# A change to a kernel

A Trainium2 kernel in Tile for eight cores. Each change is traced through the code before it is run; then its result is given, and at the end why.

## The inputs

From the reference program:

~~~python
D_MODEL = 1024
BATCH = 1
SEQ = 256
DEPTH = 2
D_SSD = D_MODEL
SSD_HEADDIM = 64
SSD_HEADS = D_SSD // SSD_HEADDIM
SSD_GROUPS = 4
HEADS_PER_GROUP = SSD_HEADS // SSD_GROUPS
SSD_STATE = 128
CHUNK = 128
CONV_WIDTH = 3
CONV_XBC = D_SSD + 2 * SSD_GROUPS * SSD_STATE
D_SC = D_MODEL
SC_GROUPS = 16
D_MIX = D_SSD + D_SC
D_FF = ((8 * D_MODEL // 3 + 255) // 256) * 256
RMS_EPS = 1e-5
DT_MIN = 1e-3
DT_MAX = 1e-1
IN_COLS = D_SSD + CONV_XBC + 2 * SSD_HEADS + 3 * D_SC
SPLIT_POINTS = (D_SSD,
                D_SSD + CONV_XBC,
                D_SSD + CONV_XBC + SSD_HEADS,
                D_SSD + CONV_XBC + 2 * SSD_HEADS,
                D_SSD + CONV_XBC + 2 * SSD_HEADS + D_SC,
                D_SSD + CONV_XBC + 2 * SSD_HEADS + 2 * D_SC)
kernel_name = 'bidir_hybrid_ssd_shortconv_convffn'
_first_inputs = setup_float32
_narrow_inputs = setup_float32
~~~

The reference program's inputs, by name, type and shape, before any split over the cores:

~~~text
x: bfloat16 [1, 256, 1024]
w_in: bfloat16 [2, 1024, 6176]
conv_xbc_w: bfloat16 [2, 3, 2048]
conv_xbc_b: bfloat16 [2, 2048]
dt_bias_f: bfloat16 [2, 16]
dt_bias_b: bfloat16 [2, 16]
a_log_f: bfloat16 [2, 16]
a_log_b: bfloat16 [2, 16]
d_skip: bfloat16 [2, 16]
ssd_norm_w: bfloat16 [2, 1024]
sc_conv_w: bfloat16 [2, 3, 1024]
w_out: bfloat16 [2, 2048, 1024]
norm1_w: bfloat16 [2, 1024]
norm2_w: bfloat16 [2, 1024]
w_ffn_up: bfloat16 [2, 1024, 5632]
ffn_conv_w: bfloat16 [2, 3, 5632]
ffn_conv_b: bfloat16 [2, 5632]
w_ffn_down: bfloat16 [2, 2816, 1024]
final_norm_w: bfloat16 [1024]
~~~

## The kernel

This version passes the check below. Parts that the changes do not touch are left out, as marked.

~~~python
import numpy as np
import ml_dtypes
import concourse.bass as bass
import concourse.tile as tile
from concourse import mybir
F32 = mybir.dt.float32
BF = mybir.dt.bfloat16
ACT = mybir.ActivationFunctionType
OP = mybir.AluOpType
ALL8 = ("core_a", "core_b", "hbm")
L = 256
EPS = 1e-5
DFF = 2816
FC = 352
TW = (128, 128, 96)
LNEXP = "natural_log_exp_and_others"
EXPTANH = "exp_and_others"
SILU = "silu_and_others"
def input_shard_spec():
    return {
        "w_out": (None, None, ALL8),
        "w_ffn_down": (None, None, ALL8),
# ... lines 23 to 32 left out
def kernel(tc: tile.TileContext, ins: dict, outs: list) -> None:
# ... lines 34 to 45 left out
    ):
        def bank(name, dt=F32, w=512):
            return ps.tile([128, w], dt, name=name, tag="bank")
        xt = sb.tile([128, 2, 1024], BF, name="xt")
        eye = sb.tile([128, 128], BF, name="eye")
        nc.scalar.dma_start(out=eye[:], in_=eye_d[:])
        n1r = sb.tile([8, 128], BF, name="n1r")
# ... lines 53 to 57 left out
        cst = sb.tile([128, 512], BF, name="cst")
        ident = eye[:]
        upm, lom, aft, bef = [cst[:, 128 * i : 128 * i + 128] for i in range(4)]
        vr = sb.tile([8, 128], BF, name="vr")
        hr = sb.tile([2, 10], BF, name="hr")
        selt = sb.tile([128, 2, 256], BF, name="selt")
        def load_heads(eng, js):
            names = ("dt_bias_f", "dt_bias_b", "a_log_f", "a_log_b", "d_skip")
            for j in js:
                eng.dma_start(out=hr[:, 2 * j : 2 * j + 2], in_=ins[names[j]][:, :])
        load_heads(nc.gpsimd, (0, 1))
        R8 = sb.tile([8, 1216], BF, name="R8")
        nc.vector.memset(R8[:, 384:512], 0.0)
        Rb = sb.tile([128, 384], BF, name="Rb")
# ... lines 72 to 74 left out
        def bc_view(a):
            return a[:, 1024:2048].rearrange("r (j c) -> r j c", j=2)[:, :, bass.ds(bco, 128)]
        ones_b = sb.tile([128, 256], BF, name="ones_b")
        nc.vector.memset(ones_b[:], 1.0)
        eps = sb.tile([128, 1], F32, name="eps")
        nc.vector.memset(eps[:], EPS)
        nc.vector.memset(Rb[:], 0.0)
        rawBC = sb.tile([128, 2, 258], BF, name="rawBC")
        xraw = sb.tile([128, 258], BF, name="xraw")
        ucv = sb.tile([128, 258], BF, name="ucv")
        rawF = [sb.tile([128, 2, 258], BF, name=f"rawF{t}") for t in range(3)]
# ... lines 86 to 106 left out
        W = [{}, {}]
        def load(l, names, after=None):
            d = W[l]
            wi = w_in[l].rearrange("(k p) c -> p k c", p=128)
            offs = {
                "B": (sp // 2) * 128 + 2048,
                "C": (sp // 2) * 128 + 2560,
                "xs": sp * 128 + 1024,
                "z": sp * 128,
                "c": sp * 128 + 4128,
                "v": sp * 128 + 5152,
                "b": sp * 128 + 3104,
            }
            todo = []
            for name in names:
                name, _, part = name.partition(".")
                k0, k1 = map(int, part.split("-")) if part else (0, 8)
                ks = slice(k0, k1)
                if name == "dt":
                    t = sb.tile([128, 8, 32], BF, name=f"w_dt{l}")
                    todo.append((t[:], wi[:, :, 3072:3104]))
                elif name in offs:
                    t = d[name] if k0 else sb.tile([128, 8, 128], BF, name=f"w_{name}{l}")
                    todo.append((t[:, ks], wi[:, ks, bass.ds(offs[name], 128)]))
                elif name == "out":
                    t = sb.tile([128, 16, 128], BF, name=f"w_out{l}")
                    wo = ins["w_out"][l].rearrange("(k p) c -> p k c", p=128)
                    todo += [(t[:, 0:8], wo[:, 0:8]), (t[:, 8:16], wo[:, 8:16])]
                elif name in ("upg", "upu"):
                    g = int(name == "upu")
                    if "up" not in d:
                        d["up"] = sb.tile([128, 2, 8, FC], BF, name=f"w_up{l}")
                    t = d["up"]
                    wu = ins["w_ffn_up"][l].rearrange("(k p) c -> p k c", p=128)
                    todo.append((t[:, g, ks], wu[:, ks, bass.ds(sp * FC + g * DFF, FC)]))
                elif name == "dn":
                    t = sb.tile([128, 8, 3, 128], BF, name=f"w_dn{l}")
                    wd = ins["w_ffn_down"][l]
                    todo.append(
                        (
                            t[:, :, 0:2, :].rearrange("p r t c -> p r (t c)"),
                            wd.rearrange("(r f) c -> r (f c)", r=8)[:, 0 : 256 * 128].rearrange(
                                "r (p q) -> p r q", p=128
                            ),
                        )
                    )
                    todo.append((t[0:96, :, 2], wd.rearrange("(r f) c -> f r c", r=8)[256:352]))
                d[name] = t
            for dst, src in todo:
                i = nc.sync.dma_start(out=dst, in_=src)
                if after is not None:
                    tc.add_manual_dep(
                        i.ins,
                        after.ins.name,
                        mybir.DependencyInfo(mybir.DependencyClass.Sync, mybir.DependencyReason.DATA),
                        reason="weight load paced behind the exchanges",
                    )
                    after = None
        load(0, ("B",))
        load(0, ("dt",))
        load_heads(nc.sync, (2, 3, 4))
        load(0, ("C",))
        nc.sync.dma_start(out=R8[0:6, 128:384].rearrange("r (j c) -> r j c", j=2), in_=bc_view(cw))
        nc.sync.dma_start(out=Rb[0:2, 128:384].rearrange("r (j c) -> r j c", j=2), in_=bc_view(cb))
        load(0, ("xs",))
        nc.sync.dma_start(out=R8[0:6, 0:128], in_=cw[:, bass.ds(sp * 128, 128)])
        nc.sync.dma_start(out=Rb[0:2, 0:128], in_=cb[:, bass.ds(sp * 128, 128)])
        load(0, ("z",))
        nc.sync.dma_start(out=vr[0:2, :], in_=ins["ssd_norm_w"][:, :])
        nc.sync.dma_start(out=R8[0:6, 384:512], in_=ins["sc_conv_w"].rearrange("l t c -> (l t) c"))
        load(0, ("c",))
        nc.sync.dma_start(out=vr[2:4, :], in_=ins["norm2_w"][:, :])
        def ffn_taps(r0, src):
            n = src.shape[0]
            nc.sync.dma_start(
                out=R8[r0 : r0 + n, 512:1216].rearrange("r (g c) -> r g c", g=2),
                in_=src.rearrange("r (g c) -> r g c", g=2)[:, :, bass.ds(sp * FC, FC)],
            )
        ffn_taps(0, ins["ffn_conv_w"].rearrange("l t c -> (l t) c"))
        load(0, ("v",))
        ffn_taps(6, ins["ffn_conv_b"])
        load(0, ("b", "out", "upg.0-4"))
        gp = nc.gpsimd.partition_id()
        fwb = sb.tile([128, 128], BF, name="fwb")
        nc.gpsimd.dma_start(out=fwb[:], in_=ins["final_norm_w"][:].unsqueeze(0).broadcast_to([128, 128]))
        nc.gpsimd.dma_start(out=vr[4:6, :], in_=ins["norm1_w"][:, bass.ds(gp * 128, 128)])
        gpar = [sb.tile([128, 8, 2], F32, name=f"gpar{l}") for l in range(2)]
        ysc_g = [sb.tile([128, 2, 8, 128], BF, name="yscg")] * 2
        yss_g = [sb.tile([128, 8, L], BF, name="yssg")] * 2
        h_g = [sb.tile([128, 2, 8, 128], BF, name=f"hg{l}") for l in range(3)]
        hpar = [sb.tile([8, L], BF, name=f"hpar{l}") for l in range(3)]
        act_g = [
            [sb.tile([TW[t], 8, L] if t < 2 else [TW[t], 2, 8, 128], BF, name=f"actg{t}") for t in range(3)]
        ] * 2
        fin_g = [sb.tile([128, 8, 128], BF, name=f"fin_g{c}") for c in range(2)]
        fin_s = [sb.tile([128, 8, 1], F32, name=f"fin_s{c}") for c in range(2)]
        shared = [*gpar, ysc_g[0], yss_g[0], *h_g, *hpar, *act_g[0], *fin_g, *fin_s]
        with tc.collective(replica_groups=groups, shared_outs=[t[:] for t in shared], sems=40) as cc:
            semi = iter(cc.sems)
            order = tc.manual_schedule()
            order.__enter__()
            dmy = pe.tile([128, 512], F32, name="dmy")
            def warm(n):
                for _ in range(n):
                    nc.tensor.matmul(dmy[:, 0:L], ones_b[:, 0:128], ones_b[:], start=True, stop=True)
            def gather(dst, src, pat="R p f -> S p R f"):
                s = next(semi)
                n = cc.remote_dma_broadcast_einops(dst, src, remote_sem=s, repeat=pat)
                cc.wait_inc(s, n, acquire=[dst])
            mk = sb.tile([1, 16], F32, name="mk")
            mki = iter(range(16))
            def mark():
                i = next(mki)
                return nc.gpsimd.memset(mk[:, i : i + 1], 0.0)
            def gather_row(dst, src):
                gather(dst, src, "R p f -> S (R p) f")
            def sumsq(name, src, dst_par):
                sq = w2.tile([128, L], BF, name=name + "_sq", tag="sq")
                for c in range(2):
                    hs = slice(128 * c, 128 * c + 128)
                    nc.scalar.activation(sq[:, hs], src[:, hs], ACT.Square)
                p = bank(name + "_sp")
                nc.tensor.matmul(p[:, 0:L], ones_b[:, 0:128], sq[:], start=True, stop=True)
                row = w2.tile([1, L], BF, name=name + "_row", tag="row")
                i = nc.vector.tensor_copy(row[:], p[0:1, 0:L])
                gather_row(dst_par[:], row[:])
                return i
            def rstd_mm(name, par, lhs, cols=False):
                p = bank(name + "_p")
                nc.tensor.matmul(p[:, 0:L], lhs, par[:], start=True, stop=True)
                if cols:
                    for c in range(2):
                        nc.tensor.matmul(
                            p[:, L + c : L + c + 1],
                            par[:, 128 * c : 128 * c + 128],
                            ones_b[0:8, 0:1],
                            start=True,
                            stop=True,
                        )
                return p
            def rstd_act(name, p, width, n=L):
                ln = w2.tile([128, 258], F32, name=name + "_ln", tag="rln")
                nc.scalar.activation(ln[:, 0:n], p[:, 0:n], ACT.Ln, scale=1.0 / width, bias=eps[:])
                r = w2.tile([128, 258], F32, name=name + "_r", tag="rr")
                nc.scalar.activation(r[:, 0:n], ln[:, 0:n], ACT.Exp, scale=-0.5)
                return r, ln
            vp = nc.vector.partition_id()
            warm(11)
            ss = sb.tile([128, 2], F32, name="ss")
            sqx = wk.tile([128, 1024], BF, name="sqx")
            nT = sb.tile([128, 8, L], BF, name="nT")
            pts = []
            for i in range(4):
# ... lines 260 to 269 left out
                if i == 0:
                    n1p = bank("n1p", BF, 128)
                    nc.tensor.transpose(n1p[:, 0:8], n1r[:], ident[0:8, 0:8])
                    n1w = sb.tile([128, 8], F32, name="n1w")
                    nc.vector.tensor_copy(n1w[:], n1p[:, 0:8])
                    for k in range(4):
                        nc.scalar.activation(
                            nT[:, k, 0:128], pt[:, 128 * k : 128 * k + 128], ACT.Copy, scale=n1w[:, k : k + 1]
                        )
                    nc.scalar.activation(sqx[:], xt[:, 1], ACT.Square, accum_out=ss[:, 1:2])
# ... lines 280 to 287 left out
            lss = sb.tile([128, 2], F32, name="lss")
            nc.scalar.activation(lss[:], ss[:], ACT.Ln, scale=1.0 / 1024, bias=eps[:])
            rs0 = sb.tile([128, 2], F32, name="rs0")
            nc.scalar.activation(rs0[:], lss[:], ACT.Exp, scale=-0.5)
            rsh = sb.tile([128, 2, 2], BF, name="rsh")
            nc.vector.tensor_copy(rsh[:, 0], rs0[:])
            nc.vector.tensor_tensor(rsh[:, 1], rs0[:], rsh[:, 0], OP.subtract)
            cvT = sb.tile([128, 4, 6], F32, name="cvT")
            fT = sb.tile([128, 2, 3, 8], F32, name="fT")
            dg = sb.tile([128, 2, 4, 3, 128], BF, name="dg")
            dI = sb.tile([128, 2, 2, 128], BF, name="dI")
            fdg = sb.tile([128, 2, 3, 3, 128], BF, name="fdg")
            def taps(dst, specs):
                p = bank("tp", BF, 64)
                for i, s in enumerate(specs):
                    n = s.shape[1]
                    nc.tensor.transpose(p[0:n, 8 * i : 8 * i + 6], s, ident[0:6, 0:6])
                nc.vector.tensor_copy(dst, p[:, 0 : 8 * len(specs)].rearrange("p (n f) -> p n f", f=8)[:, :, 0:6])
# ... lines 306 to 320 left out
            def make_dg(l, js, eng):
                for j in js:
                    diag(eng, dg[:, l, j], cvT[:, j, 3 * l : 3 * l + 3])
            def make_dI(l, eng):
                diag(eng, dI[:, l], dsk[:, l])
            def make_fdg(l, eng, gt):
                for g, t in gt:
                    n = TW[t]
                    diag(eng, fdg[0:n, g, t, :, 0:n], fT[0:n, g, t, 3 * l : 3 * l + 3])
            FG = [(0, 0), (0, 1), (1, 0), (0, 2), (1, 1), (1, 2)]
            pf = sb.tile([128, 6], F32, name="pf")
            h = sb.tile([128, L], F32, name="h0")
            def vec_params():
                p = bank("vp", BF, 16)
                nc.tensor.transpose(p[:, 0:6], vr[0:6], ident[0:6, 0:6])
                nc.vector.tensor_copy(pf[:], p[:, 0:6])
                nc.vector.tensor_scalar(pf[:, 0:2], pf[:, 0:2], 0.5, None, OP.mult)
                taps(cvT[:, 3:4], [R8[0:6, 384:512]])
                make_dg(0, (3,), nc.gpsimd)
            def ffn_params():
                p = bank("tpf", BF, 64)
                for g in range(2):
                    for t in range(3):
                        o = 512 + FC * g
                        s = R8[:, o + t : o + 256 : 2] if t < 2 else R8[:, o + 256 : o + 352]
                        nc.tensor.transpose(p[0 : TW[t], 24 * g + 8 * t : 24 * g + 8 * t + 8], s, ident[0:8, 0:8])
                pv = p[:, 0:48].rearrange("p (g t f) -> p g t f", g=2, t=3)
                nc.vector.tensor_copy(fT[:, :, 0:2], pv[:, :, 0:2])
                nc.vector.tensor_copy(fT[0:96, :, 2], pv[0:96, :, 2])
            def residual_input():
                p = bank("xsT", BF, 256)
                for c in range(2):
                    nc.tensor.transpose(p[:, 128 * c : 128 * c + 128], xs_sl[:, c], ident)
                return p
            for l in range(2):
                w = W[l]
                def nk(k, c=None, nT=nT, l=l):
                    if l == 0:
                        return nT[:, k] if c is None else nT[:, k, 128 * c : 128 * c + 128]
                    return nT[:, :, k] if c is None else nT[:, c, k]
                def proj(p, name, w=w, c=None):
                    for k in range(8):
                        nc.tensor.matmul(p, w[name][:, k], nk(k, c), start=k == 0, stop=k == 7)
                def two(t):
                    return t[:].rearrange("p (n f) -> p n f", n=2)
# ... lines 366 to 370 left out
                def my_dt(c, pdt=pdt):
                    v = pdt[:, 32 * c : 32 * c + 32].rearrange("p (j h) -> p j h", j=2)
                    return v[:, :, bass.ds(vp * 2, 2)]
                def proj_dt(c, w=w):
                    for k in range(8):
                        nc.tensor.matmul(
                            pdt[:, 32 * c : 32 * c + 32], nk(k, c), w["dt"][:, k], start=k == 0, stop=k == 7
                        )
                if l == 0:
# ... lines 380 to 382 left out
                    for ll in range(2):
                        nc.tensor.matmul(hp[:, 10 * ll : 10 * ll + 10], selt[0:2, ll, 0:128], hr[:], start=True, stop=True)
                    pr = bank("r0p")
                    for c in range(2):
                        for i in range(2):
                            nc.tensor.matmul(
                                pr[:, 128 * c : 128 * c + 128],
                                rsh[:, i, c : c + 1].broadcast_to([128, 128]),
                                ident,
                                start=i == 0,
                                stop=i == 1,
                            )
                    rstd = w2.tile([128, 258], F32, name="rstd0", tag="rr")
                    rcol = rs0
                    rsq = w2.tile([128, L], F32, name="rsq0", tag="rsq")
                    hb = sb.tile([128, 2, 10], F32, name="hb")
                    nc.vector.tensor_copy(hb[:], hp[:, 0:20].rearrange("p (l c) -> p l c", l=2))
                    xb = wk.tile([128, 2, 4], F32, name="xb")
# ... lines 401 to 411 left out
                    nx = wk.tile([128, 2, 4], F32, name="nx")
                    nc.vector.scalar_tensor_tensor(nx[:], xb[:], -1.0, xb[:], OP.mult, OP.min)
                    nA = sb.tile([128, 2, 4], F32, name="nA")
                    nc.scalar.copy(rstd[:, 0:L], pr[:, 0:L])
                    warm(2)
                    nc.vector.tensor_tensor(rawBC[:, 0, 1:257], pB[:, 0:L], rstd[:, 0:L], OP.mult)
                    proj(pC[:, 0:L], "C")
                else:
                    proj_dt(0)
                    proj(pB[:, 0:128], "B", c=0)
                    proj_dt(1)
                    proj(pB[:, 128:L], "B", c=1)
                    pr = rstd_mm("r1", hpar[1], ones_b[0:8, 0:128], cols=True)
                    rstd, ln1 = rstd_act("r1", pr, 1024, 258)
                    rcol = rstd[:, L:258]
                    rsq = w2.tile([128, L], F32, name="rsq1", tag="rsq")
                    for c in range(2):
                        proj(pC[:, 128 * c : 128 * c + 128], "C", c=c)
                if l == 1:
                    xb = wk.tile([128, 2, 4], F32, name="xb")
# ... lines 432 to 440 left out
                    nx = wk.tile([128, 2, 4], F32, name="nx")
                    nc.vector.scalar_tensor_tensor(nx[:], xb[:], -1.0, xb[:], OP.mult, OP.min)
                ex = wk.tile([128, 2, 4], F32, name="ex")
                nc.scalar.activation(ex[:], nx[:], ACT.Exp)
                lg = wk.tile([128, 2, 4], F32, name="lg")
# ... lines 446 to 451 left out
                dt = wk.tile([128, 2, 4], F32, name="dt")
                nc.vector.scalar_tensor_tensor(dt[:], xb[:], 0.0, lg[:], OP.max, OP.add)
                av = wk.tile([128, 2, 4], BF, name="av")
                nc.vector.scalar_tensor_tensor(
                    av[:], dt[:], -1.0, nA[:, l].unsqueeze(1).broadcast_to([128, 2, 4]), OP.mult, OP.mult
                )
                aup = wk.tile([128, 2, 2, 2, 128], BF, name="aup")
                def mk_aup(g):
                    (nc.vector if g == 0 else nc.gpsimd).tensor_tensor(
                        aup[:, g],
                        (upm if g == 0 else lom).unsqueeze(1).unsqueeze(1).broadcast_to([128, 2, 2, 128]),
                        av[:, :, 2 * g : 2 * g + 2].rearrange("p c h -> p h c").unsqueeze(3).broadcast_to([128, 2, 2, 128]),
                        OP.mult,
                    )
                mk_aup(1)
                dt8 = wk.tile([128, 2, 4], F32, name="dt8")
                nc.gpsimd.tensor_scalar(dt8[:], dt[:], 0.125, None, OP.mult)
                nc.vector.tensor_tensor(rawBC[:, 1, 1:257], pC[:, 0:L], rstd[:, 0:L], OP.mult)
                if l == 0:
                    dsk = sb.tile([128, 2, 2], F32, name="dsk")
                    nc.gpsimd.tensor_scalar(dsk[:], hb[:, :, 8:10], 0.5, None, OP.mult)
                    make_dI(0, nc.gpsimd)
                tBC = wk.tile([128, 2, L], F32, name="tBC")
                BC = wk.tile([128, 2, L], BF, name="BC")
# ... lines 476 to 509 left out
                ea = wk.tile([128, 4], F32, name="ea")
                nc.scalar.activation(ea[:], pcv[1][:, L : L + 4], ACT.Exp)
                wo = wk.tile([128, 2, 2], F32, name="wo")
# ... lines 513 to 516 left out
                E = wk.tile([128, 3, 2, 2, 128], BF, name="E")
                def diag_decay(g):
                    v = bank("vd")
                    nc.tensor.matmul(v[:], aft if g == 0 else bef, aup[:, g], start=True, stop=True)
                    nc.scalar.activation(
                        E[:, g], v[:].rearrange("p (h c f) -> p h c f", h=2, c=2), ACT.Exp
                    )
                def off_decay():
                    v = bank("voff")
                    for g in range(2):
                        nc.tensor.matmul(
                            v[:, 256 * g : 256 * g + 256], ones_b[:, 0:128], aup[:, g, :, 1 - g], start=True, stop=True
                        )
                    return v
                def off_exp(v):
                    nc.scalar.activation(
                        E[:, 2].rearrange("p h c f -> p c h f"),
                        v[:].rearrange("p (c h f) -> p c h f", c=2, h=2),
                        ACT.Exp,
                    )
# ... lines 537 to 544 left out
                tx = wk.tile([128, 256], F32, name="tx")
                nc.scalar.activation(tx[:], pcx[:, 0:L], ACT.Tanh, scale=0.5)
                xk = wk.tile([128, 2, 128], BF, name="xk")
# ... lines 548 to 550 left out
                xd = wk.tile([128, 2, 2, 2, 64], BF, name="xd")
# ... lines 552 to 558 left out
                xo = wk.tile([128, 2, 2, 64], BF, name="xo")
# ... lines 560 to 574 left out
                scs = wk.tile([128, 3, 2, 128], BF, name="scs")
# ... lines 576 to 591 left out
                M = wk.tile([128, 3, 2, 2, 128], BF, name="M")
# ... lines 593 to 599 left out
                zr = wk.tile([128, L], F32, name="zr")
                nc.vector.tensor_tensor(zr[:], pz[:, 0:L], rstd[:, 0:L], OP.mult)
                tz = wk.tile([128, L], F32, name="tz")
                nc.scalar.activation(tz[:], zr[:], ACT.Tanh, scale=0.5)
                nc.vector.tensor_tensor(
                    M[:, 2], E[:, 2], scs[:, 2].unsqueeze(1).broadcast_to([128, 2, 2, 128]), OP.mult
                )
                if l == 0:
                    xs_sl = wk.tile([128, 2, 128], BF, name="xs_sl")
                    nc.gpsimd.tensor_copy(xs_sl[:], xt[:, :, bass.ds(gp * 128, 128)])
                    ffn_params()
                    make_fdg(0, nc.gpsimd, FG[1:3])
                else:
                    make_fdg(1, nc.gpsimd, FG[3:])
                sz = wk.tile([128, L], F32, name="sz")
                nc.vector.scalar_tensor_tensor(sz[:], tz[:], 1.0, zr[:], OP.add, OP.mult)
                pc = bank("pc")
                def proj_c(ks, w=w):
                    for k in ks:
                        nc.tensor.matmul(pc[:, 0:L], w["c"][:, k], nk(k), start=k == 0, stop=k == 7)
                proj_c(range(5))
                y = bank("y")
                for hh in range(2):
                    for c in range(2):
                        o = y[64 * hh : 64 * hh + 64, 128 * c : 128 * c + 128]
                        q = 1 - c
                        nc.tensor.matmul(o, xk[:, c, 64 * hh : 64 * hh + 64], dI[:, l, hh], start=True, stop=False)
                        nc.tensor.matmul(o, xd[:, 0, c, hh], M[:, 0, hh, c], start=False, stop=False)
                        nc.tensor.matmul(o, xd[:, 1, c, hh], M[:, 1, hh, c], start=False, stop=False)
                        nc.tensor.matmul(o, xo[:, q, hh], M[:, 2, hh, q], start=False, stop=True)
                y2 = wk.tile([128, L], F32, name="y2")
                nc.vector.tensor_tensor(y2[:], y[:, 0:L], sz[:], OP.mult)
                yw = wk.tile([128, L], BF, name="yw")
                nc.vector.tensor_scalar(yw[:], y2[:], pf[:, l : l + 1], None, OP.mult)
                sq = w2.tile([128, L], BF, name="gsq", tag="sq")
                nc.scalar.activation(sq[:], y2[:], ACT.Square)
                nc.scalar.preload_act_table_set(LNEXP)
                proj_c(range(5, 8))
                pv = bank("pv")
                for k in range(8):
                    if k == 5:
                        pg = bank("pg")
                        for c in range(2):
                            nc.tensor.matmul(
                                pg[:, c : c + 1], sq[:, 128 * c : 128 * c + 128], ones_b[:, 0:1], start=True, stop=True
                            )
                        gcol = w2.tile([128, 2], F32, name="gcol", tag="gcol")
                        igc = nc.vector.tensor_copy(gcol[:], pg[:, 0:2])
                        gather(gpar[l][:], gcol[:])
                        gather(yss_g[l][:], yw[:])
                        load(l, ("upg.4-6",) if l == 0 else ("upg.0-2",), igc)
                    nc.tensor.matmul(pv[:, 0:L], w["v"][:, k], nk(k), start=k == 0, stop=k == 7)
                csb = wk.tile([128, L], BF, name="csb")
                nc.vector.tensor_tensor(csb[:], pc[:, 0:L], rsq[:], OP.mult)
                nc.vector.tensor_tensor(ucv[:, 1:257], pv[:, 0:L], csb[:], OP.mult)
                pb = bank("pb")
                proj(pb[:, 0:L], "b")
                def group_rms(l=l):
                    gs = wk.tile([128, 2, 4], F32, name="gs")
                    nc.vector.tensor_reduce(
                        gs[:],
                        gpar[l][:].rearrange("p (g r) c -> p c g r", r=2),
                        axis=mybir.AxisListType.X,
                        op=OP.add,
                    )
                    gl = wk.tile([128, 8], F32, name="gl")
                    nc.scalar.activation(
                        gl[:], gs[:].rearrange("p c g -> p (c g)"), ACT.Ln, scale=1.0 / 1024, bias=eps[:]
                    )
                    gr = wk.tile([128, 8], BF, name="gr")
                    nc.scalar.activation(gr[:], gl[:], ACT.Exp, scale=-0.5)
                    return gr
                if l == 1:
                    gr = group_rms()
                pcs = bank("csc")
                for t in range(3):
                    nc.tensor.matmul(pcs[:, 0:L], dg[:, l, 3, t], ucv[:, t : t + L], start=t == 0, stop=t == 2)
                if l == 0:
                    gr = group_rms()
                    make_fdg(0, nc.scalar, FG[:1])
                bsb = wk.tile([128, L], F32, name="bsb")
                nc.vector.tensor_tensor(bsb[:], pb[:, 0:L], rstd[:, 0:L], OP.mult)
                for c in range(2):
                    ys = w2.tile([128, 128], BF, name="ys", tag="ys")
                    hs = slice(128 * c, 128 * c + 128)
                    iys = nc.vector.tensor_tensor(ys[:], pcs[:, hs], bsb[:, hs], OP.mult)
                    gather(ysc_g[l][:, c], ys[:])
                load(l, ("upg.6-8", "upu.0-2") if l == 0 else ("upg.2-6",), iys)
                if l == 0:
                    h0p = residual_input()
                rg = wk.tile([128, 4, L], BF, name="rg")
                prg = {}
                for gs in ((0,), (2, 3), (1,)):
                    p = bank("prg")
                    for i, g in enumerate(gs):
                        prg[g] = p[:, L * i : L * i + L]
                        for c in range(2):
                            nc.tensor.matmul(
                                p[:, L * i + 128 * c : L * i + 128 * c + 128],
                                gr[:, 4 * c + g : 4 * c + g + 1].broadcast_to([128, 128]),
                                ident,
                                start=True,
                                stop=True,
                            )
                    if gs[0] != 0:
                        nc.scalar.copy(
                            rg[:, gs[0] : gs[-1] + 1],
                            p[:, 0 : L * len(gs)].rearrange("p (g f) -> p g f", f=L),
                        )
                yn = wk.tile([128, 8, L], BF, name="yn")
                for g in (0, 2, 3, 1):
                    nc.vector.tensor_tensor(
                        yn[:, 2 * g : 2 * g + 2],
                        yss_g[l][:, 2 * g : 2 * g + 2],
                        (prg[0] if g == 0 else rg[:, g]).unsqueeze(1).broadcast_to([128, 2, L]),
                        OP.mult,
                    )
                if l == 0:
                    nc.vector.tensor_copy(h[:], h0p[:])
                    make_fdg(0, nc.scalar, FG[3:5])
                    make_fdg(0, nc.gpsimd, FG[5:])
                def residual(pp, h, hsc, wcol, name, dst, par, early=None):
                    h2 = sb.tile([128, L], F32, name=name)
                    for c in range(2):
                        hs = slice(128 * c, 128 * c + 128)
                        hw = w2.tile([128, 128], BF, name=name + "w", tag="hw")
                        ihw = nc.vector.scalar_tensor_tensor(
                            hw[:], pp[c][:, 0:128], pf[:, wcol : wcol + 1], hsc[:, hs], OP.mult, OP.add
                        )
                        gather(dst[:, c], hw[:])
                        nc.vector.tensor_tensor(h2[:, hs], pp[c][:, 0:128], h[:, hs], OP.add)
                    if early:
                        load(*early, ihw)
                    warm(5)
                    return h2, sumsq(name, h2, par)
                def scaled(h, wcol):
                    t = wk.tile([128, L], F32, name="hsc")
                    nc.vector.tensor_scalar(t[:], h[:], pf[:, wcol : wcol + 1], None, OP.mult)
                    return t
                hsc = scaled(h, 2 + l)
                po = [bank("po0"), bank("po1")]
                def outp(c, ks):
                    for k in ks:
                        src = yn[:, k % 8, 128 * c : 128 * c + 128] if k < 8 else ysc_g[l][:, c, k % 8]
                        nc.tensor.matmul(
                            po[c][:, 0:128], w["out"][:, k], src, start=k == 0, stop=k == (3 if c == 0 else 15)
                        )
                warm(2)
                for k in (0, 4, 6):
                    for c in range(2):
                        outp(c, range(k, k + 2))
                outp(0, range(8, 16))
                outp(0, range(2, 4))
                outp(1, range(2, 4))
                outp(1, range(8, 16))
                h, irow = residual(po, h, hsc, 2 + l, f"hm{l}", h_g[l], hpar[2 * l], (0, ("upu.2-6",)) if l == 0 else (1, ("upg.6-8",)))
                load(l, ("upu.6-8", "dn") if l == 0 else ("upu.0-4", "upu.4-8", "dn"), irow)
                if l == 0:
                    load(1, ("dt", "B"))
                    make_dI(1, nc.gpsimd)
                    make_dg(1, (1, 2, 0), nc.gpsimd)
                pu, pc2 = {}, {}
                if l == 0:
                    hsc = scaled(h, 5)
                else:
                    hp2 = wk.tile([128, 2, L], BF, name="hp2")
                    nc.vector.tensor_copy(hp2[:, 0], h[:])
                    nc.vector.tensor_tensor(hp2[:, 1], h[:], hp2[:, 0], OP.subtract)
                def up(t, g, c=None, ks=range(8), w=w, l=l):
                    n = TW[t]
                    if not c and ks[0] == 0:
                        pu[t, g] = bank("pu")
                    o = pu[t, g][0:n, 0:L] if c is None else pu[t, g][0:n, 128 * c : 128 * c + 128]
                    for k in ks:
                        lhs = w["up"][:, g, k, t:256:2] if t < 2 else w["up"][:, g, k, 256:352]
                        rhs = h_g[l][:, :, k] if c is None else h_g[l][:, c, k]
                        nc.tensor.matmul(o, lhs, rhs, start=k == 0, stop=k == 7)
                def ev(t, g):
                    n = TW[t]
                    nc.vector.tensor_tensor(
                        rawF[t][0:n, g, 1:257], pu[t, g][0:n, 0:L], r2[0:n, 0:L], OP.mult
                    )
                def conv(t, g, l=l):
                    n = TW[t]
                    pc2[t, g] = bank("cu")
                    for k in range(3):
                        nc.tensor.matmul(
                            pc2[t, g][0:n, 0:L],
                            fdg[0:n, g, t, k, 0:n],
                            rawF[t][0:n, g, k : k + L],
                            start=k == 0,
                            stop=k == 2,
                        )
                def act(t, l=l):
                    n = TW[t]
                    sg = w2.tile([128, L], F32, name="sg", tag="sg")
# ... lines 796 to 798 left out
                    for c in range(2 if t == 2 else 1):
                        hs = slice(128 * c, 128 * c + 128) if t == 2 else slice(0, L)
                        at = w2.tile([128, L], BF, name="at", tag="at2" if t == 2 else "at")
                        iat = nc.vector.scalar_tensor_tensor(
                            at[0:n, hs],
                            (pch[c][0:n, 0:128] if t == 2 else pc2[t, 1][0:n, hs]),
                            fT[0:n, 1, t, 6 + l : 7 + l],
                            sg[0:n, hs],
                            OP.add,
                            OP.mult,
                        )
                        gather(act_g[l][t][:, c] if t == 2 else act_g[l][t][:], at[0:n, hs])
                    if l == 0 and t == 2:
                        load(1, ("C.0-4",), iat)
                    if l == 0 and t == 0:
                        make_dg(1, (3,), nc.gpsimd)
                pd = []
                def down(t, c, rs=range(8), w=w, l=l, pd=pd):
                    for r in rs:
                        src = act_g[l][t][:, c, r] if t == 2 else act_g[l][t][:, r, 128 * c : 128 * c + 128]
                        wt = w["dn"][0 : TW[t], r, t]
                        lhs, rhs = (wt, src) if l == 0 else (src, wt)
                        nc.tensor.matmul(
                            pd[c][:, 0:128], lhs, rhs, start=l == 0 and t == 0 and r == 0, stop=t == 2 and r == 7
                        )
                def residual_in(c, pd=pd):
                    for i in range(2):
                        nc.tensor.matmul(
                            pd[c][:, 0:128], hp2[:, i, 128 * c : 128 * c + 128], ident, start=i == 0, stop=False
                        )
                puh, pch = [], []
                def up21(c, ks=range(8), w=w, l=l, puh=puh):
                    if ks[0] == 0:
                        puh.append(bank("puh"))
                    def mm(a, b, k, rhs):
                        nc.tensor.matmul(
                            puh[c][0:96, a:b], w["up"][:, 1, k, 256:352], rhs, start=k == 0, stop=k == 7
                        )
                    for k in ks:
                        if c == 0:
                            mm(0, 128, k, h_g[l][:, 0, k])
                        else:
                            mm(0, 126, k, h_g[l][:, 1, k, 2:128])
                    if c == 0 and ks[-1] == 7:
                        for k in range(8):
                            mm(128, 130, k, h_g[l][:, 1, k, 0:2])
                def ev21(c, puh=puh):
                    a, b = ((0, 130), (130, 256))[c]
                    nc.vector.tensor_tensor(
                        rawF[2][0:96, 1, 1 + a : 1 + b], puh[c][0:96, 0 : b - a], r2[0:96, a:b], OP.mult
                    )
                def conv21(c, pch=pch):
                    pch.append(bank("cuh"))
                    for k in range(3):
                        nc.tensor.matmul(
                            pch[c][0:96, 0:128],
                            fdg[0:96, 1, 2, k, 0:96],
                            rawF[2][0:96, 1, 128 * c + k : 128 * c + k + 128],
                            start=k == 0,
                            stop=k == 2,
                        )
                if l == 0:
                    for c in range(2):
                        up(0, 0, c)
                        up(1, 0, c)
                else:
                    for ks in (range(6), range(6, 8)):
                        for t in range(3):
                            up(t, 0, 0, ks)
                    for t in range(3):
                        up(t, 0, 1)
                pr2 = rstd_mm(f"r2{l}", hpar[2 * l], ones_b[0:8, 0:128])
                r2, _ = rstd_act(f"r2{l}", pr2, 1024)
                nc.scalar.preload_act_table_set(SILU)
                if l == 0:
                    up(2, 0)
                up(0, 1)
                for t, g in ((0, 0), (1, 0), (0, 1), (2, 0)):
                    ev(t, g)
                conv(0, 0)
                conv(1, 0)
                conv(0, 1)
                act(0)
                up(1, 1)
                ev(1, 1)
                conv(2, 0)
# ... lines 885 to 890 left out
                ev21(1)
                pd += [bank("pd0"), bank("pd1")]
                if l == 1:
                    residual_in(0)
# ... lines 895 to 897 left out
                conv21(1)
                act(2)
                nc.scalar.preload_act_table_set(LNEXP)
                for t, c in ((0, 1), (1, 0), (2, 0), (1, 1), (2, 1)):
                    down(t, c)
                if l == 0:
                    h, irow = residual(pd, h, hsc, 5, "hf0", h_g[2], hpar[1], (1, ("C.4-8",)))
                    load(1, ("xs", "z", "c", "v", "b", "out"), irow)
                    nT = h_g[2]
                    make_fdg(1, nc.gpsimd, FG[:3])
            res = xt
            ov = out[0].rearrange("(c p) d -> p c d", p=128)
            fr = wk.tile([128, 2], F32, name="fr_s")
            def fin_out(c):
                ot = w2.tile([128, 128], BF, name="ot", tag="ot")
                sqf = w2.tile([128, 128], BF, name="sqf", tag="sqf")
                fs = w2.tile([128, 1], F32, name="fs", tag="fs")
                nc.scalar.activation(sqf[:], pd[c][:, 0:128], ACT.Square, accum_out=fs[:])
                nc.vector.tensor_tensor(ot[:], pd[c][:, 0:128], fwb[:], OP.mult)
                gather(fin_s[c][:], fs[:])
                gather(fin_g[c][:], ot[:])
            def fin_rms(c):
                ft = w2.tile([128, 1], F32, name="ft", tag="ft")
                nc.vector.tensor_reduce(ft[:], fin_s[c][:, :, 0], axis=mybir.AxisListType.X, op=OP.add)
                fl = w2.tile([128, 1], F32, name="fl", tag="fl")
                nc.scalar.activation(fl[:], ft[:], ACT.Ln, scale=1.0 / 1024, bias=eps[:])
                nc.scalar.activation(fr[:, c : c + 1], fl[:], ACT.Exp, scale=-0.5)
            def fin_scale(c, n):
                g = fin_g[c][:].rearrange("p r f -> p (r f)")
                nc.vector.tensor_scalar(res[:, c, 0:n], g[:, 0:n], fr[:, c : c + 1], None, OP.mult)
                if n < 1024:
                    nc.scalar.activation(res[:, c, n:], g[:, n:], ACT.Copy, scale=fr[:, c : c + 1])
                (nc.sync if c == 0 else nc.scalar).dma_start(out=ov[:, c], in_=res[:, c])
            fin_out(0)
# ... lines 932 to 935 left out
            fin_scale(1, 704)
            order.__exit__(None, None, None)
~~~

## The check

Each version is built for the chip and then run in the instruction-level simulator with its race detector on. The run must end, and the outputs must be finite and agree with the reference within bounds. A version can fail by a data race, a semaphore race, a deadlock, NaN or inf, wrong values, a read of memory that it has not written, or a refusal by the build. The simulator fills memory that was never written with NaN and refuses most reads of bytes that still belong to an earlier tile. Tile gives a tile its slot at its first write; tiles of one tag take their slots in the order in which the code first writes them, while other ready work may be reordered; a deadlock over slots is found when the kernel is built. The race detector takes semaphore waits and drains, with what follows from them, as order. Queue order serves between TensorE's matmuls and transposes, except in the row-tile case below; on another engine it does not order a compute instruction's write after an earlier compute instruction's read, whatever the distance. It also counts as data races, when nothing orders them, two engines on one PSUM bank and 32-partition quadrant, reads included; two matmuls from different row tiles of one tiling mode into one bank and quadrant; and two Pool instructions in which different Q7 cores both read or both write the same 16 partitions, the cores being counted from each operand's start partition. A wait on an engine's compute instruction covers its earlier compute instructions. Most reads of SBUF or PSUM bytes last written under another tensor's name are refused, padding included.

## Change 1, to the kernel above

~~~diff
--- before.py
+++ after.py
@@ -185,14 +185,14 @@
         ffn_taps(0, ins["ffn_conv_w"].rearrange("l t c -> (l t) c"))
         load(0, ("v",))
         ffn_taps(6, ins["ffn_conv_b"])
-        load(0, ("b", "out", "upg.0-4"))
+        load(0, ("b", "out", "upg.0-3"))
         gp = nc.gpsimd.partition_id()
         fwb = sb.tile([128, 128], BF, name="fwb")
         nc.gpsimd.dma_start(out=fwb[:], in_=ins["final_norm_w"][:].unsqueeze(0).broadcast_to([128, 128]))
         nc.gpsimd.dma_start(out=vr[4:6, :], in_=ins["norm1_w"][:, bass.ds(gp * 128, 128)])
         gpar = [sb.tile([128, 8, 2], F32, name=f"gpar{l}") for l in range(2)]
         ysc_g = [sb.tile([128, 2, 8, 128], BF, name="yscg")] * 2
-        yss_g = [sb.tile([128, 8, L], BF, name="yssg")] * 2
+        yss_g = [sb.tile([128, 2, 8, 128], BF, name="yssg")] * 2
         h_g = [sb.tile([128, 2, 8, 128], BF, name=f"hg{l}") for l in range(3)]
         hpar = [sb.tile([8, L], BF, name=f"hpar{l}") for l in range(3)]
         act_g = [
@@ -225,12 +225,14 @@
                 for c in range(2):
                     hs = slice(128 * c, 128 * c + 128)
                     nc.scalar.activation(sq[:, hs], src[:, hs], ACT.Square)
-                p = bank(name + "_sp")
-                nc.tensor.matmul(p[:, 0:L], ones_b[:, 0:128], sq[:], start=True, stop=True)
-                row = w2.tile([1, L], BF, name=name + "_row", tag="row")
-                i = nc.vector.tensor_copy(row[:], p[0:1, 0:L])
-                gather_row(dst_par[:], row[:])
-                return i
+                def send():
+                    p = bank(name + "_sp")
+                    nc.tensor.matmul(p[:, 0:L], ones_b[:, 0:128], sq[:], start=True, stop=True)
+                    row = w2.tile([1, L], BF, name=name + "_row", tag="row")
+                    i = nc.vector.tensor_copy(row[:], p[0:1, 0:L])
+                    gather_row(dst_par[:], row[:])
+                    return i
+                return send
             def rstd_mm(name, par, lhs, cols=False):
                 p = bank(name + "_p")
                 nc.tensor.matmul(p[:, 0:L], lhs, par[:], start=True, stop=True)
@@ -418,6 +420,8 @@
                     proj(pC[:, 0:L], "C")
                 else:
                     proj_dt(0)
+                    irow = send_sumsq()
+                    load(1, ("xs.4-8", "z", "c", "v", "b", "out"), irow)
                     proj(pB[:, 0:128], "B", c=0)
                     proj_dt(1)
                     proj(pB[:, 128:L], "B", c=1)
@@ -645,9 +649,10 @@
                             )
                         gcol = w2.tile([128, 2], F32, name="gcol", tag="gcol")
                         igc = nc.vector.tensor_copy(gcol[:], pg[:, 0:2])
+                        gather(yss_g[l][:, 0], yw[:, 0:128])
                         gather(gpar[l][:], gcol[:])
-                        gather(yss_g[l][:], yw[:])
-                        load(l, ("upg.4-6",) if l == 0 else ("upg.0-2",), igc)
+                        gather(yss_g[l][:, 1], yw[:, 128:L])
+                        load(l, ("upg.3-6",) if l == 0 else ("upg.0-2",), igc)
                     nc.tensor.matmul(pv[:, 0:L], w["v"][:, k], nk(k), start=k == 0, stop=k == 7)
                 csb = wk.tile([128, L], BF, name="csb")
                 nc.vector.tensor_tensor(csb[:], pc[:, 0:L], rsq[:], OP.mult)
@@ -676,7 +681,6 @@
                     nc.tensor.matmul(pcs[:, 0:L], dg[:, l, 3, t], ucv[:, t : t + L], start=t == 0, stop=t == 2)
                 if l == 0:
                     gr = group_rms()
-                    make_fdg(0, nc.scalar, FG[:1])
                 bsb = wk.tile([128, L], F32, name="bsb")
                 nc.vector.tensor_tensor(bsb[:], pb[:, 0:L], rstd[:, 0:L], OP.mult)
                 for c in range(2):
@@ -684,9 +688,13 @@
                     hs = slice(128 * c, 128 * c + 128)
                     iys = nc.vector.tensor_tensor(ys[:], pcs[:, hs], bsb[:, hs], OP.mult)
                     gather(ysc_g[l][:, c], ys[:])
-                load(l, ("upg.6-8", "upu.0-2") if l == 0 else ("upg.2-6",), iys)
+                load(l, ("upg.6-8",) if l == 0 else ("upg.2-8",), iys)
                 if l == 0:
                     h0p = residual_input()
+                def scaled(h, wcol):
+                    t = wk.tile([128, L], F32, name="hsc")
+                    nc.scalar.activation(t[:], h[:], ACT.Copy, scale=pf[:, wcol : wcol + 1])
+                    return t
                 rg = wk.tile([128, 4, L], BF, name="rg")
                 prg = {}
                 for gs in ((0,), (2, 3), (1,)):
@@ -706,19 +714,26 @@
                             rg[:, gs[0] : gs[-1] + 1],
                             p[:, 0 : L * len(gs)].rearrange("p (g f) -> p g f", f=L),
                         )
-                yn = wk.tile([128, 8, L], BF, name="yn")
-                for g in (0, 2, 3, 1):
-                    nc.vector.tensor_tensor(
-                        yn[:, 2 * g : 2 * g + 2],
-                        yss_g[l][:, 2 * g : 2 * g + 2],
-                        (prg[0] if g == 0 else rg[:, g]).unsqueeze(1).broadcast_to([128, 2, L]),
-                        OP.mult,
-                    )
-                if l == 0:
-                    nc.vector.tensor_copy(h[:], h0p[:])
+                yn = wk.tile([128, 2, 8, 128], BF, name="yn")
+                def norm_y(c, gs):
+                    hs = slice(128 * c, 128 * c + 128)
+                    for g in gs:
+                        nc.vector.tensor_tensor(
+                            yn[:, c, 2 * g : 2 * g + 2],
+                            yss_g[l][:, c, 2 * g : 2 * g + 2],
+                            (prg[0][:, hs] if g == 0 else rg[:, g, hs]).unsqueeze(1).broadcast_to([128, 2, 128]),
+                            OP.mult,
+                        )
+                norm_y(0, (0, 2, 3, 1))
+                if l == 0:
+                    nc.scalar.copy(h[:], h0p[:])
+                hsc = scaled(h, 2 + l)
+                norm_y(1, (0, 2))
+                if l == 0:
+                    make_fdg(0, nc.scalar, FG[:1])
                     make_fdg(0, nc.scalar, FG[3:5])
                     make_fdg(0, nc.gpsimd, FG[5:])
-                def residual(pp, h, hsc, wcol, name, dst, par, early=None):
+                def residual(pp, h, hsc, wcol, name, dst, par, early=None, mid=None):
                     h2 = sb.tile([128, L], F32, name=name)
                     for c in range(2):
                         hs = slice(128 * c, 128 * c + 128)
@@ -727,35 +742,31 @@
                             hw[:], pp[c][:, 0:128], pf[:, wcol : wcol + 1], hsc[:, hs], OP.mult, OP.add
                         )
                         gather(dst[:, c], hw[:])
+                        if c == 0 and mid:
+                            mid()
                         nc.vector.tensor_tensor(h2[:, hs], pp[c][:, 0:128], h[:, hs], OP.add)
                     if early:
                         load(*early, ihw)
-                    warm(5)
                     return h2, sumsq(name, h2, par)
-                def scaled(h, wcol):
-                    t = wk.tile([128, L], F32, name="hsc")
-                    nc.vector.tensor_scalar(t[:], h[:], pf[:, wcol : wcol + 1], None, OP.mult)
-                    return t
-                hsc = scaled(h, 2 + l)
                 po = [bank("po0"), bank("po1")]
                 def outp(c, ks):
                     for k in ks:
-                        src = yn[:, k % 8, 128 * c : 128 * c + 128] if k < 8 else ysc_g[l][:, c, k % 8]
+                        src = yn[:, c, k % 8] if k < 8 else ysc_g[l][:, c, k % 8]
                         nc.tensor.matmul(
-                            po[c][:, 0:128], w["out"][:, k], src, start=k == 0, stop=k == (3 if c == 0 else 15)
+                            po[c][:, 0:128], w["out"][:, k], src, start=k == 0, stop=k == 15
                         )
                 warm(2)
-                for k in (0, 4, 6):
-                    for c in range(2):
-                        outp(c, range(k, k + 2))
-                outp(0, range(8, 16))
-                outp(0, range(2, 4))
-                outp(1, range(2, 4))
-                outp(1, range(8, 16))
-                h, irow = residual(po, h, hsc, 2 + l, f"hm{l}", h_g[l], hpar[2 * l], (0, ("upu.2-6",)) if l == 0 else (1, ("upg.6-8",)))
-                load(l, ("upu.6-8", "dn") if l == 0 else ("upu.0-4", "upu.4-8", "dn"), irow)
-                if l == 0:
-                    load(1, ("dt", "B"))
+                def outp_all(c):
+                    outp(c, range(2))
+                    outp(c, range(4, 8))
+                    outp(c, range(2, 4))
+                    outp(c, range(8, 16))
+                def second():
+                    norm_y(1, (3, 1))
+                    outp_all(1)
+                outp_all(0)
+                h, send_sumsq = residual(po, h, hsc, 2 + l, f"hm{l}", h_g[l], hpar[2 * l], (0, ("upu.0-4",)) if l == 0 else (1, ("upu.0-2",)), second)
+                if l == 0:
                     make_dI(1, nc.gpsimd)
                     make_dg(1, (1, 2, 0), nc.gpsimd)
                 pu, pc2 = {}, {}
@@ -809,8 +820,9 @@
                         )
                         gather(act_g[l][t][:, c] if t == 2 else act_g[l][t][:], at[0:n, hs])
                     if l == 0 and t == 2:
+                        load(1, ("C.4-8",), iat)
+                    if l == 0 and t == 0:
                         load(1, ("C.0-4",), iat)
-                    if l == 0 and t == 0:
                         make_dg(1, (3,), nc.gpsimd)
                 pd = []
                 def down(t, c, rs=range(8), w=w, l=l, pd=pd):
@@ -857,21 +869,18 @@
                             start=k == 0,
                             stop=k == 2,
                         )
-                if l == 0:
-                    for c in range(2):
-                        up(0, 0, c)
-                        up(1, 0, c)
-                else:
-                    for ks in (range(6), range(6, 8)):
-                        for t in range(3):
-                            up(t, 0, 0, ks)
-                    for t in range(3):
-                        up(t, 0, 1)
+                for c in range(2):
+                    up(0, 0, c)
+                    up(1, 0, c)
+                    if c == 0:
+                        irow = send_sumsq()
+                        load(l, ("upu.4-8", "dn") if l == 0 else ("upu.2-6", "upu.6-8", "dn"), irow)
+                        if l == 0:
+                            load(1, ("dt", "B"))
+                up(2, 0)
                 pr2 = rstd_mm(f"r2{l}", hpar[2 * l], ones_b[0:8, 0:128])
                 r2, _ = rstd_act(f"r2{l}", pr2, 1024)
                 nc.scalar.preload_act_table_set(SILU)
-                if l == 0:
-                    up(2, 0)
                 up(0, 1)
                 for t, g in ((0, 0), (1, 0), (0, 1), (2, 0)):
                     ev(t, g)
@@ -901,8 +910,7 @@
                 for t, c in ((0, 1), (1, 0), (2, 0), (1, 1), (2, 1)):
                     down(t, c)
                 if l == 0:
-                    h, irow = residual(pd, h, hsc, 5, "hf0", h_g[2], hpar[1], (1, ("C.4-8",)))
-                    load(1, ("xs", "z", "c", "v", "b", "out"), irow)
+                    h, send_sumsq = residual(pd, h, hsc, 5, "hf0", h_g[2], hpar[1], (1, ("xs.0-4",)))
                     nT = h_g[2]
                     make_fdg(1, nc.gpsimd, FG[:3])
             res = xt
~~~

### Trace

1. The hunks in order:
   - (a) The first `upg` load takes `upg.0-3`, and `yss_g` becomes `[128, 2, 8, 128]`.
   - (b) `sumsq` returns a closure `send` that holds the bank, the row and the gather.
   - (c) Layer 1 calls `send_sumsq()` after `proj_dt(0)`, then loads `xs.4-8` and the rest.
   - (d) The yss gather is split in two around the gpar gather, and `upg.3-6` follows.
   - (e) `make_fdg(0, nc.scalar, FG[:1])` moves later, load pieces shift, and `scaled` moves to ScalarE.
   - (f) `yn` becomes `[128, 2, 8, 128]` through `norm_y`, and `h` is copied by ScalarE.
   - (g) `residual` gains `mid` and loses `warm(5)`.
   - (h) `outp_all` is added, with `second` as the mid step.
   - (i) `C.0-4` goes to act 0 and `C.4-8` to act 2.
   - (j) The up loop is unified, with the send after `c == 0`.
   - (k) hf0 loads `xs.0-4` early.

2. Are all weight pieces loaded once and before use? For layer 0, upg is 0-3, 3-6, 6-8 and upu is 0-4, 4-8. For layer 1, upg is 0-2, 2-8 and upu is 0-2, 2-6, 6-8. Each covers 0 to 8. `t = d[name] if k0 else sb.tile(...)` needs the first part first. `C.0-4` comes at act(0), before `C.4-8` at act(2); `xs.0-4` comes in the hf0 residual, before `xs.4-8` in the next iteration. The up tile is made under `if "up" not in d`. No piece is missing.

3. Can a paced load block TensorE? The sync queue in layer 0 runs upg.3-6 (igc), upg.6-8 (iys), upu.0-4 (ihw), upu.4-8 and dn (irow), dt and B, C.0-4 and C.4-8 (iat), xs.0-4 (ihw). `irow` needs the sum matmul, issued after `up(0, 0, 0)` and `up(1, 0, 0)`, which read only upg. The first upu reader, `up(0, 1)`, comes after the send. In layer 1 `proj_dt(0)` stands before the send and reads only `dt`, already loaded; xs, z, c, v, b and out are read after the send. The queue has no cycle.

4. Semaphores: `sems=40`. In the printed gathers each layer now uses 2 (yss) + 1 (gpar) + 2 (ysc) + 2 (h) + 1 (row) + 4 (act) = 12, so 24. hf0 adds 3 and the end 4: 31. Before it was 29. Each gather takes a fresh `next(semi)`, so no wait shares one.

5. Gather shapes: `yss_g[l][:, 0]` is `[128, 8, 128]` and the source `yw[:, 0:128]` is `[128, 128]`, the same pair as `gather(ysc_g[l][:, c], ys[:])`. `S p R f` gives rank R in dim 1. `norm_y` takes `yss_g[l][:, c, 2 * g : 2 * g + 2]`, ranks 2g and 2g+1, against `rg[:, g, hs]`. `gr` column `4 * c + g` lies in columns `128 * c` of each prg block, so `hs` picks the right half. `outp` reads `yn[:, c, k % 8]`. The old sums are kept.

6. Does a reader in `norm_y` lack its producer? Calls for c=0 cover (0, 2, 3, 1). Calls for c=1 cover (0, 2), then (3, 1) inside `second`, before `outp_all(1)`. rg 1, 2 and 3 are written by ScalarE; group 0 comes from `prg[0]` in PSUM, the only PSUM input. All eight blocks of `yn[:, 1]` exist before `outp(1, ...)` reads them.

7. Could a peer overwrite `yss_g` for layer 1 while this core still reads layer 0? The last reads are `norm_y(1, (3, 1))`. `outp_all(1)` reads their results, `hw` for c=1 reads `po[1]`, and that goes out by `gather(dst[:, c], hw[:])`. A peer's `up(0, 0, 1)` reads that block from all ranks; its act, down and layer-1 yw all come after. ysc is read by `outp` with k 8 to 15, also ahead of the same `hw`. act_g reads in `down` precede the hf0 gathers likewise. The chain orders the reuse.

8. Accumulation: in `outp_all` k runs 0, 1, 4 to 7, 2, 3, 8 to 15; start is on k=0 and stop on k=15, the real last. po0 and po1 are separate banks, so the first_mm bit-clearing over a whole bank that the Trainium skill's PSUM page describes hits no open group. In the up loop `pu[0, 0]` closes columns 0:128 at k=7 before columns 128:256 start; clearing bits leaves data, and a finished group needs none.

9. Bank slots: before the first `ev`, writes run pu00, pu10, sp, pu20, r2p, pu01: six tiles, sp freed by its row copy and r2p by `Ln`. Layer 0 previously held the same six in another order, and layer 1 the same six. The count of slots is in left-out lines. At layer 1, sp falls between pdt and pB, and its reader, the row copy on VectorE, needs only PE's sp. po1 is first written within `second`, after po0, with no other bank tile between. `prg[0]` is released by `norm_y(1, (0, 2))`, before po1 is needed. No wait for a slot points forward.

10. Does the late send starve anything? `sq` is written by ScalarE in `residual`; the `sq` tag's next tile is gsq of layer 1 (or hm1), written after the send. `hpar[1]` is read by `rstd_mm("r1", ...)` after the send, `hpar[2 * l]` after the up loop. A core waiting in `proj_dt(0)` or `up(0, 0, 0)` needs only h blocks, gathered by all cores before their sends. No cross-core cycle.

11. ScalarE `nc.scalar.copy(h[:], h0p[:])` reads bf16 PSUM into fp32 SBUF, which is legal, and `scaled` takes `pf` as a `[128, 1]` scale. `h` is written before `scaled(h, 2 + l)`. The name `scaled` is defined before both calls. `FG[:1]` still precedes `conv(0, 0)`; the body of diag is left out, but its arguments are the same. `warm(5)` wrote only `dmy`, which no printed line reads.

12. Space: `yss_g` and `yn` keep 4096 bytes per partition; no tile is added.

13. No fault stands. The riskiest access is the split, twice-used `yss_g`, closed by the `hw` gather for c=1, which depends on the last `norm_y`. The forecast is a pass, with the hidden bank count as the remaining doubt.

Verdict before the run: it passes the check (chance of passing: 86 in 100).

### Result

The version passed the check.

## Why change 1 passed

A near version read memory that it had not written, or went out of bounds:

~~~text
concourse.bass_interp.WorkerFailure: Worker process crashed during simulation: 1 (exit code 1), 2 (exit code 1), 3 (exit code 1), 4 (exit code 1), 5 (exit code 1), 6 (exit code 1), 7 (exit code 1), 8 (exit code 1)
Worker 1 raised RuntimeError: Attempt to read data for sbuf tensor yn_581 (id: 105) accessed memory that's uninitialized
(The other workers' errors are in this exception's `raised`, and on stderr.)
~~~

From that version to this one:

~~~diff
--- before.py
+++ after.py
@@ -757,10 +757,14 @@
                         )
                 warm(2)
-                for c in range(2):
+                def outp_all(c):
                     outp(c, range(2))
                     outp(c, range(4, 8))
                     outp(c, range(2, 4))
                     outp(c, range(8, 16))
-                h, send_sumsq = residual(po, h, hsc, 2 + l, f"hm{l}", h_g[l], hpar[2 * l], (0, ("upu.0-4",)) if l == 0 else (1, ("upu.0-2",)), lambda: norm_y(1, (3, 1)))
+                def second():
+                    norm_y(1, (3, 1))
+                    outp_all(1)
+                outp_all(0)
+                h, send_sumsq = residual(po, h, hsc, 2 + l, f"hm{l}", h_g[l], hpar[2 * l], (0, ("upu.0-4",)) if l == 0 else (1, ("upu.0-2",)), second)
                 if l == 0:
                     make_dI(1, nc.gpsimd)
~~~

The easiest place to break was the order of `yn[:, 1]`: its groups 0 and 2 are written by `norm_y(1, (0, 2))`, but groups 3 and 1 only by the call in the middle of `residual`. Here that call and the readers sit in one function, `norm_y(1, (3, 1))` followed by `outp_all(1)`, so the code writes all eight blocks before `outp(1, ...)` reads any of them. Of `yn`, `outp_all(0)` reads only `yn[:, 0]`, complete after `norm_y(0, (0, 2, 3, 1))`.

The near version ran `for c in range(2):` over all the `outp` calls and passed `lambda: norm_y(1, (3, 1))` as `mid`. For c=1, `outp(c, range(4, 8))` therefore reads block 6, in group 3, before any line has written it. The message, "sbuf tensor yn_581 ... accessed memory that's uninitialized", fits. It names the tensor but not the block; in code order block 6 is the first that is read unwritten.

The deciding rule is the simulator's, shown by the message: a matmul's read of bytes never written is refused. No dependency that Tile adds by itself orders a read behind a write that stands later in the code. For `yss_g` reuse, the c=1 `hw` gather follows `po[1]`, hence every `norm_y` read.

The trace in hindsight. The forecast was right. Step 6 decided it: "All eight blocks of `yn[:, 1]` exist before `outp(1, ...)` reads them", which is exactly what the near version lacked. Step 13 instead named `yss_g` as the riskiest access.

Step 10 is false for the hm0 send where it says "the `sq` tag's next tile is gsq of layer 1 (or hm1)". After `hm0_sq` comes `hf0_sq`, written in the hf0 `residual`; gsq of layer 1 follows that, then `hm1_sq`. The conclusion stands, since the hm0 send precedes `hf0_sq`.

Step 9 rested on left-out lines for the bank count and for where `pdt` and `pB` are made; step 11 on the unseen diag. The pass settles the bank-slot doubt for the checker; chip behaviour is not run.

To carry over. When a normalisation is split into halves and part of it moves into a callback, list for each consumer matmul the blocks it reads and find, in code order, the call that writes each one first.
